# A change to a kernel

A Trainium2 kernel in Tile. Each change is traced through the code before it is run; then its result is given, and at the end why.

## The inputs

From the reference program:

~~~python
D_MODEL = 1024
BATCH = 1
SEQ = 512
DEPTH = 1
PLE_DIM = 256
N_HEADS = 8
HEAD_DIM = 64
N_KV_HEADS = 2
HEADS_PER_GROUP = N_HEADS // N_KV_HEADS
L_CMP = 32
D_STRIDE = 16
CMP_HIDDEN = 256
L_SLC = 64
N_SEL = 16
WINDOW = 512
Q_BLOCK = 128
N_BUCKETS = 32
MAX_EXACT = N_BUCKETS // 2
MAX_DISTANCE = 128
D_CONV = D_MODEL // 2
CONV_WIDTH = 31
D_FF = 2816
FFN_CONV_WIDTH = 3
EPS = 1e-6
NEG = -1e30
FORCE = 1e4
N_CONV_IN = 2 * D_CONV
N_Q = N_HEADS * HEAD_DIM
N_KV = 6 * N_KV_HEADS * HEAD_DIM
N_NSA_GATE = 3 * N_HEADS
N_MERGE = 2 * D_MODEL
N_IN = N_CONV_IN + N_Q + N_KV + N_NSA_GATE + N_MERGE
kernel_name = "hybrid_conformer_nsa_gated_block"
_first_inputs = setup_inputs
_narrow_inputs = setup_inputs
~~~

The reference program's inputs, by name, type and shape:

~~~text
x: float32 [1, 512, 1024]
p: float32 [1, 1, 512, 256]
rel_bias: float32 [32, 8]
norm_mix: float32 [1, 1024]
w_in: float32 [1, 1024, 4376]
conv_dw_w: float32 [1, 31, 512]
conv_dw_b: float32 [1, 512]
conv_ln_g: float32 [1, 512]
conv_ln_b: float32 [1, 512]
w_conv_out: float32 [1, 512, 1024]
cmp_pe_k: float32 [1, 32, 64]
cmp_pe_v: float32 [1, 32, 64]
w_ck1: float32 [1, 2048, 256]
w_ck2: float32 [1, 256, 64]
w_cv1: float32 [1, 2048, 256]
w_cv2: float32 [1, 256, 64]
w_attn_out: float32 [1, 512, 1024]
w_out: float32 [1, 1024, 1024]
norm_ffn: float32 [1, 1024]
w_up: float32 [1, 1024, 5632]
ffn_dw_w: float32 [1, 3, 5632]
ffn_dw_b: float32 [1, 5632]
w_down: float32 [1, 2816, 1024]
norm_ple: float32 [1, 1024]
w_ple_gate: float32 [1, 1024, 1024]
w_ple: float32 [1, 256, 1024]
norm_final: float32 [1024]
~~~

## The kernel

This version passes the check below. Parts that the changes do not touch are left out, as marked.

~~~python
import math
from contextlib import ExitStack
import numpy as np
import concourse.bass as bass
import concourse.tile as tile
from concourse import mybir
from concourse._compat import with_exitstack
F32 = mybir.dt.float32
F32R = mybir.dt.float32r
AF = mybir.ActivationFunctionType
ALU = mybir.AluOpType
AX = mybir.AxisListType
P = 128
S = 512
D = 1024
NT = S // P
KC = D // P
NH = 8
DH = 64
NG = 2
HPG = 4
NCMP = 31
L_CMP = 32
D_CONV = 512
CONV_W = 31
D_FF = 2816
NF = D_FF // P
PLE = 256
EPS = 1e-6
BIG = 1e30
ACT_SCALED = ((2,), (0,), (0, 1), (0, 1, 2))
N_BEFORE = 21
LATE = 2
PARTS = 2
X_AT = 6
CMP_AT = 9
Z_NAMES = "01cv2kKA3BCD"
SCORE_AT = {1: ((0, 1, 2, 3),), 2: ((0, 1), (2, 3)), 3: ((0, 1), (2,), (3,)), 4: ((0, 1), (2,), (3,), ())}
SCALE_AT = {1: ((0, 1, 2, 3),), 2: ((0, 1, 2, 3), ()), 3: ((0, 1), (2, 3), ()), 4: ((0, 2), (1, 3), (), ())}
CAT_WAIT = 1
TAPS_Z = (0.63, 0.63, 0.63, 0.63, 0.63, 0.63, 0.63, 0.63, 0.63, 0.63, 0.63, 0.71, 0.63, 0.63, 0.63, 0.63, 0.72, 0.72, 0.64, 0.7, 0.7, 0.7, 0.7, 0.7)
TAIL = (0, 0.41, 0.03, 0.41, 0.72, 0.86, 0.86, 0.72, 0.34, 0.36, 1.24, 0.86, 1.0, 0.86, 0.86, 0.86, 0.86, 0.86)
FILL = (2.0, 2.08, 2.08, 2.08, 2.08, 1.76, 1.8, 2.08, 1.29, 2.42, 2.42, 2.42, 2.42, 2.05, 2.09, 2.29, 1.86, 2.09)
N_STEPS = (1, 2, 3, 4)
ORDER = [(t, g, b) for t in (3, 2, 1, 0) for g in range(NG) for b in range(2)]
TAPS = (0.53, 0.94, 0.94, 0.94, 0.94, 0.9, 0.9, 0.9, 0.9, 2.1, 1.57, 2.63, 2.1, 0.7, 0.7, 0.7, 0.7, 0.74)
WARM = 3
WJ = 528
VL = 656
C_U = 0
C_Q = 1024
C_KV = 1536
C_NG = 2304
C_MG = 2328
def _t5_bucket(n):
    n = np.maximum(n, 0)
    nf = np.maximum(n, 16).astype(np.float32)
    large = 16 + (np.log(nf / np.float32(16)) / np.float32(math.log(8.0)) * np.float32(16)).astype(np.int32)
    return np.where(n < 16, n, np.minimum(large, 31))
def _constants():
    i = np.arange(VL)
    dist = 511 - i
    neg_onehot = np.zeros((33, VL), np.float32)
    bucket = np.where(dist >= 0, _t5_bucket(dist), 32)
    neg_onehot[bucket, i] = -1.0
    ident = np.eye(P, dtype=np.float32)
    cmask = (np.arange(P)[:, None] >= 16 * np.arange(8)[None, :] + 31).astype(np.float32)
    return neg_onehot, np.ascontiguousarray(np.concatenate([ident, cmask], axis=1))
@with_exitstack
def block_kernel(ctx: ExitStack, tc: tile.TileContext, x, p, rel_bias, norm_mix, w_in, conv_dw_w, conv_dw_b,
                 conv_ln_g, conv_ln_b, w_conv_out, cmp_pe_k, cmp_pe_v, w_ck1, w_ck2, w_cv1, w_cv2,
                 w_attn_out, w_out, norm_ffn, w_up, ffn_dw_w, ffn_dw_b, w_down, norm_ple, w_ple_gate,
                 w_ple, norm_final, neg_onehot, consts_in, out):
    nc = tc.nc
    pool = lambda name, bufs, **kw: ctx.enter_context(tc.tile_pool(name=name, bufs=bufs, **kw))
    cst = pool("cst", 1)
    sb = pool("sb", 1)
    psum = pool("psum", 1, space=bass.MemoryType.PSUM)
    dram = pool("dram", 1, space=bass.MemoryType.DRAM)
    PHASE_TAGS = (("A", "B", "VV", "W", "accX", "aT", "oT"),
                  ("x2", "hf", "ppT", "ple", "tt", "second", "gain"))
    phases = [tc.tile_pool(name=name, bufs=1, reuse_waits="tile") for name in ("mixers", "channels")]
    phase = [phases[0].__enter__(), None]
    def next_phase():
        phases[0].__exit__(None, None, None)
        phase[:] = None, ctx.enter_context(phases[1])
    ctx.enter_context(tc.manual_schedule())
    def ps(shape=(P, 512)):
        return psum.tile(list(shape), F32, name="ps", tag="ps", bufs=8)
    def work(name, shape, dtype=F32, tag=None, bufs=1):
        tag = tag or name
        home = next((p_ for p_, tags in zip(phase, PHASE_TAGS) if tag in tags), sb)
        return home.tile(list(shape), dtype, name=name, tag=tag, bufs=bufs)
    def f32(ap):
        return ap.bitcast(F32)
    def hi_of(dst, src, scale=1.0):
        nc.scalar.activation(dst, src, AF.Copy, scale=scale)
    def lo_of(dst, src, hi, engine=nc.vector):
        engine.tensor_tensor(dst, src, f32(hi), op=ALU.subtract)
    def cols(w, k0, nk, c0, n):
        return w[k0 * P:(k0 + nk) * P, c0:c0 + n].rearrange("(k p) n -> p k n", p=P)
    def mm_w(o, hl, j, cs, a_hi, a_lo, start, stop):
        nc.tensor.matmul(o, hl[:, 0, j, cs], a_hi, start=start, stop=False)
        nc.tensor.matmul(o, hl[:, 0, j, cs], a_lo, start=False, stop=False)
        nc.tensor.matmul(o, hl[:, 1, j, cs], a_hi, start=False, stop=stop)
    def mm_block(o, hl, j0, a, start):
        for k in range(4):
            nc.tensor.matmul(o, hl[:, 0, j0 + k, :], a[:, 0, k, :], start=start and k == 0, stop=False, skip_group_check=True)
            nc.tensor.matmul(o, hl[:, 0, j0 + k, :], a[:, 1, k, :], start=False, stop=False, skip_group_check=True)
            nc.tensor.matmul(o, hl[:, 1, j0 + k, :], a[:, 0, k, :], start=False, stop=k == 3, skip_group_check=True)
    def mm_a(o, a_hi, a_lo, w_hi, w_lo, start, stop):
        nc.tensor.matmul(o, a_hi, w_hi, start=start, stop=False)
        nc.tensor.matmul(o, a_hi, w_lo, start=False, stop=False)
        nc.tensor.matmul(o, a_lo, w_hi, start=False, stop=stop)
    pieces = []
    def z_piece(c0):
        pieces.append((("z", c0), [cols(w_in, 0, KC, c0, P)], KC, P, "whl"))
    def cmp_piece(kv, q):
        pieces.append((("cmp", kv, q), [cols((w_ck1, w_cv1)[kv], 4 * q, 4, 0, 256)], 4, 256, None))
    ple = {}
    def rows_pieces(name, w, ks):
        for n in range(2):
            for i in range(0, len(ks), 2):
                nk = len(ks[i:i + 2])
                pieces.append(((name, n, ks[i]), [cols(w, ks[i], nk, 512 * n, 512)], nk, 512, "whl"))
    def ple_piece(n):
        pieces.append((("ple", n), [cols(w_ple, 0, 2, 512 * n, 512)], 2, 512, "whl"))
    def glu_pieces(c):
        return [C_U + D_CONV + c * P, C_U + c * P]
    by_name = {"c": [C_KV], "v": [C_KV + P], "k": [C_KV + 2 * P], "K": [C_KV + 4 * P]}
    by_name.update({str(c): glu_pieces(c) for c in range(4)})
    by_name.update({"ABCD"[c]: [C_Q + c * P] for c in range(4)})
    Z_ORDER = [c0 for name in Z_NAMES for c0 in by_name[name]] + [C_MG + m * P for m in range(16)]
    CMP_AFTER = CMP_AT
    for i, c0 in enumerate(Z_ORDER):
        z_piece(c0)
        if CMP_AFTER <= i < CMP_AFTER + 8:
            cmp_piece((i - CMP_AFTER) // 4, (i - CMP_AFTER) % 4)
    MIX_ORDER = tuple((name, m2) for name in ("co", "ao") for m2 in range(4))
    for name, m2 in MIX_ORDER:
        w = w_conv_out if name == "co" else w_attn_out
        pieces.append(((name, m2), [cols(w, 0, 4, 256 * m2, 256)], 4, 256, "whl"))
    rows_pieces("out", w_out, list(range(KC)))
    def up_raw(f):
        pieces.append((("11raw", f), [cols(w_up, 0, KC, f * P, P)], KC, P, "first"))
        pieces.append((("22raw", f), [cols(w_up, 0, KC, (NF + f) * P, P)], KC, P, "second"))
    def up_sums(*names):
        for name, f in names:
            pieces.append(((name, f), None, 4 if name == "22" else KC, P, "add" if name in ("a", "b") else "sum"))
    FFN_GROUPS = ((0, 7), (7, 14), (14, NF))
    DOWN_IN = {f1 + 1: (f0, f1) for f0, f1 in FFN_GROUPS if f1 < NF}
    up_raw(0)
    up_sums(("a", 0), ("b", 0))
    up_raw(1)
    ple_piece(0)
    up_sums(("a", 1), ("11", 0), ("11", 1), ("t12", 0), ("t34", 0), ("b", 1), ("t12", 1), ("22", 0))
    for f in range(1, NF):
        if f + 1 < NF:
            up_raw(f + 1)
            up_sums(("a", f + 1), ("b", f + 1))
        if f + 2 < NF:
            up_sums(("11", f + 1))
        if f in DOWN_IN:
            f0, f1 = DOWN_IN[f]
            rows_pieces("down%d" % f0, w_down, list(range(f0, f1)))
        up_sums(("t34", f))
        if f + 2 < NF:
            up_sums(("t12", f + 1))
        if f + 2 == NF:
            up_sums(("11", f + 1))
        up_sums(("22", f))
        if f + 2 == NF:
            up_sums(("t12", f + 1))
    rows_pieces("down%d" % FFN_GROUPS[-1][0], w_down, list(range(*FFN_GROUPS[-1])))
    ple_piece(1)
    rows_pieces("gate", w_ple_gate, list(range(KC)))
    CUT = 4
    class Stream:
        limit, parts = CUT, 1
        adds = 1
        dmas = cuts = taken = raws = wholes = seconds = hls = call = 0
        def __init__(self):
            self.raw, self.hl, self.asked, self.stages = {}, {}, {}, []
            self.block, self.sums = {}, {}
            self.last, self.mark = None, work("mark", (P, 1))
        def pump(self, force=False, most=9):
            most += self.cuts
            while self.stages:
                self.work()
            while self.cuts < min(self.dmas, most) and (force or self.asked[self.cuts] < self.call):
                i = self.cuts
                key, _, a, b, tag = pieces[i]
                if tag in ("first", "second"):
                    self.blocks(key[1], self.raw[i], tag)
                    most += 1
                elif tag == "add":
                    if self.stages or not self.adds:
                        break
                    self.adds -= 1
                    self.add(*key)
                elif tag == "sum":
                    src, at = self.sums[key]
                    if self.hls >= self.limit or self.call < at:
                        break
                    hl = work("whl", (P, 2, a, b), F32R, tag="whl", bufs=CUT)
                    self.hl[i] = hl
                    self.cut(hl, src, a)
                    if key[0] == "22" and key[1] > 0:
                        self.last = f32(hl[:, 1, a - 1, b - 1:])
                    self.hls += 1
                    self.seconds -= key[0] == "22"
                    self.raws -= key[0] == "11"
                elif tag is not None:
                    if tag == "whl" and self.hls >= self.limit:
                        break
                    hl = work("whl", (P, 2, a, b), F32R, tag=tag, bufs=CUT if tag == "whl" else 1)
                    self.hl[i] = hl
                    self.cut(hl, self.raw[i], a)
                    if key == ("ple", 0):
                        self.last = f32(hl[:, 1, a - 1, b - 1:])
                    self.hls += tag == "whl"
                    self.raws -= key != ("ple", 0)
                self.cuts += 1
            while self.dmas < len(pieces):
                i = self.dmas
                key, srcs, a, b, tag = pieces[i]
                if tag in ("sum", "add"):
                    self.asked[i] = self.call
                    self.dmas += 1
                    continue
                if key == ("ple", 0):
                    ple[0] = work("ple", (P, NT, 512))
                    raw = ple[0][:, 2:4, :]
                else:
                    n, home, most = self.raws, "wraw", 2
                    if tag is None:
                        n, home = self.wholes, "pT"
                    elif tag == "second":
                        n, home = self.seconds, "second"
                        if key[1] > 1:
                            home, most = "second" if key[1] % 2 else "pT", 3 if 3 in hsum else n
                    if n == most:
                        break
                    raw = work("wraw", (P, a, b), tag=home, bufs=2)
                    self.raws += tag not in (None, "second")
                c = 0
                for src in srcs:
                    n = src.shape[-1]
                    nc.sync.dma_start(raw[:, :, c:c + n], src)
                    c += n
                self.raw[i], self.asked[i] = raw, self.call
                self.seconds += tag == "second"
                self.wholes += tag is None
                self.dmas += 1
            self.call += 1
        def blocks(self, f, raw, tag):
            for name, j in zip(("11", "21") if tag == "first" else ("12", "22"), (0, 4)):
                self.block[name, f] = raw[:, j:j + 4]
            if tag == "first":
                self.sums["11", f] = raw, self.call
            else:
                self.sums["22", f] = raw[:, 4:8], self.call
        def add(self, name, f):
            to = work("tt", (P, KC, P), tag="tt", bufs=3)
            at = lambda name: self.block[name, f]
            sub = lambda to, x_, y_: nc.gpsimd.tensor_tensor(to, x_, y_, op=ALU.subtract)
            if name == "a":
                t1, t2 = to[:, 0:4], to[:, 4:8]
                if self.last is not None:
                    nc.gpsimd.tensor_copy(self.mark, self.last)
                    self.last = None
                self.block["t2", f] = t2
                sub(t1, at("12"), at("11"))
                sub(t2, at("22"), t1)
                self.sums["t12", f] = to, self.call + 1
            else:
                sub(to[:, 4:8], at("21"), at("t2"))
                sub(to[:, 0:4], at("22"), at("12"))
                self.sums["t34", f] = to, self.call + 1
        def cut(self, hl, raw, a, engine=nc.vector):
            n = self.parts
            ks = [slice(a * j // n, a * (j + 1) // n) for j in range(n)]
            for j in range(n + 1):
                def stage(j=j):
                    if j < n:
                        hi_of(hl[:, 0, ks[j]], raw[:, ks[j]])
                    if j:
                        lo_of(hl[:, 1, ks[j - 1]], raw[:, ks[j - 1]], hl[:, 0, ks[j - 1]], engine)
                self.stages.append(stage)
            self.work()
        def work(self):
            if self.stages:
                self.stages.pop(0)()
        def take(self, *key):
            while pieces[self.taken][4] in ("first", "second", "add"):
                self.taken += 1
            i = self.taken
            assert pieces[i][0] == key, (pieces[i][0], key)
            if i >= self.cuts - 2:
                while self.stages:
                    self.work()
            self.taken += 1
            for _ in range(9):
                if self.cuts <= i:
                    self.pump(force=True)
                    while self.stages:
                        self.work()
            return self.hl[i] if pieces[i][4] is not None else self.raw[i]
        def done(self):
            self.hls -= 1
        def done_raw(self):
            self.wholes -= 1
    st = Stream()
    x_rows = x.rearrange("(t p) d -> t p d", p=P)
    xt = []
    def load_x(t):
        xt.append(work("xin", (P, D), tag="act", bufs=8))
        nc.sync.dma_start(xt[t], x_rows[t])
    def load_gain(g):
        gb = work("gain", (P, D), tag="gain") if phase[1] else work("gain", (P, D), tag="oT", bufs=2)
        nc.sync.dma_start(gb, bass.AP(tensor=g.tensor, offset=g.offset, ap=[[0, P], [1, D]]))
        return gb[:, 0:512], gb[:, 512:D]
    VNG = ((0, 3), (3, 3), (6, 2))
    vraw = work("vraw", (P, KC, 280), tag="B", bufs=2)
    def load_vng(k0, nk):
        nc.sync.dma_start(vraw[:, k0:k0 + nk, 0:P], cols(w_in, k0, nk, C_KV + 3 * P, P))
        nc.sync.dma_start(vraw[:, k0:k0 + nk, P:280], cols(w_in, k0, nk, C_KV + 5 * P, P + 24))
    grow = work("grow", (1, D), tag="act", bufs=8)
    nc.sync.dma_start(grow, norm_mix.unsqueeze(0))
    load_x(0)
    ci = cst.tile([P, P + 8], F32, name="ci")
    nc.sync.dma_start(ci, consts_in)
    ident = ci[:, :P]
    cmask = ci[:, P:P + 8]
    load_vng(*VNG[0])
    load_x(1)
    load_vng(*VNG[1])
    load_x(2)
    load_vng(*VNG[2])
    load_x(3)
    st.pump()
    sg = cst.tile([P, NT, 3 * NH], F32, name="sg")
    mhalf = cst.tile([P, 1], F32, name="mhalf")
    nc.gpsimd.memset(mhalf, -0.5)
    ones = work("ones", (1, P), tag="sc", bufs=2)
    nc.gpsimd.memset(ones, 1.0)
    gain = [ps(), ps()]
    for n in range(2):
        nc.tensor.matmul(gain[n], ones, grow[:, n * 512:(n + 1) * 512], start=True, stop=True)
    warm = ps()
    for _ in range(WARM):
        nc.tensor.matmul(warm[:, :P], ones, grow[:, 0:P], start=True, stop=True)
    nc.scalar.activation(sg[:, 0, 0:1], mhalf, AF.Sigmoid)
    class Norm:
        def __init__(self, row, gain):
            self.row, self.gain = row, gain
            self.ss = work("ss", (P, 3), tag="ss", bufs=8)
        def half(self, n):
            return self.row[:, n * 512:(n + 1) * 512]
        def square_sum(self, i, n):
            junk = work("junk", (P, 512), tag="tmp", bufs=3)
            nc.scalar.activation(junk, self.half(n), AF.Square, scale=D ** -0.5, accum_out=self.ss[:, i:i + 1])
        def first(self):
            self.square_sum(0, 0)
            nc.gpsimd.tensor_scalar(self.ss[:, 1:2], self.ss[:, 0:1], EPS, None, op0=ALU.add)
        def second(self):
            self.square_sum(2, 1)
            self.finish()
        def finish(self):
            ss = self.ss
            self.rs = work("rstd", (P, 1), tag="rstd", bufs=4)
            nc.gpsimd.tensor_tensor(self.rs, ss[:, 2:3], ss[:, 1:2], op=ALU.add)
            nc.gpsimd.tensor_tensor(self.rs, self.rs, mhalf, op=ALU.pow)
        def rows(self, halves=False):
            if halves:
                self.h = [work("hhalf", (P, 512), tag="S", bufs=8) for _ in range(2)]
            else:
                h = work("hrow", (P, 2, 512), tag="pT", bufs=2)
                self.h = [h[:, n] for n in range(2)]
            for n in range(2):
                nc.vector.scalar_tensor_tensor(self.h[n], self.half(n), self.rs, self.gain[n],
                                               op0=ALU.mult, op1=ALU.mult)
        def to_T(self, hT, t):
            for n in range(2):
                pt = ps((P, 4, P))
                for k in range(4):
                    nc.tensor.transpose(pt[:, k, :], self.h[n][:, k * P:(k + 1) * P], ident)
                ks, ts = slice(4 * n, 4 * n + 4), slice(t * P, (t + 1) * P)
                hi_of(hT[:, 0, ks, ts], pt)
                lo_of(hT[:, 1, ks, ts], pt, hT[:, 0, ks, ts])
    def vec_rows(name, parts):
        R = sum(a.shape[0] for a in parts)
# ... lines 393 to 397 left out
        v = cst.tile([P, R], F32, name=name)
        def turn():
            pt = ps((P, P))
            nc.tensor.transpose(pt[:, :R], nat[:R, :], ident[:R, :R])
            nc.vector.tensor_copy(v, pt[:, :R])
# ... lines 403 to 405 left out
    VV = work("VV", (P, NT, 2 * NG, 2, DH), F32R, tag="VV")
    vng_w, vng_o = [], {}
    def vng_cut(i, engine):
        k0, nk = VNG[i]
        hl = work("vhl", (P, 2, nk, 280), F32R, tag="whl", bufs=CUT)
        hi_of(hl[:, 0], vraw[:, k0:k0 + nk])
        engine.tensor_tensor(hl[:, 1], vraw[:, k0:k0 + nk], f32(hl[:, 0]), op=ALU.subtract)
        vng_w.append(hl)
        st.hls += 1
    def vng(t, *parts):
# ... lines 416 to 425 left out
        if 2 in parts:
# ... lines 427 to 429 left out
            lo_of(VV[:, t, :, 1, :], v, VV[:, t, :, 0, :])
    norms = [Norm(xt[t], gain) for t in range(NT)]
    def norm_in(t):
        norms[t].first()
        norms[t].second()
        norms[t].rows()
    rel = cst.tile([33, NH], F32, name="rel")
# ... lines 437 to 443 left out
    n0.first()
    h0 = work("hrow", (P, 2, 512), tag="pT", bufs=2)
    n0.h = [h0[:, n] for n in range(2)]
    nc.vector.tensor_tensor_reduce(n0.h[1], n0.half(1), n0.half(1), 1.0 / D, 0.0, op0=ALU.mult, op1=ALU.add,
# ... lines 448 to 454 left out
    norms[1].first()
    norms[1].second()
    norms[0].to_T(hT, 0)
    norms[1].rows()
    vng_cut(1, nc.vector)
    norms[2].first()
    norms[2].second()
    vng(0, 0)
    norms[1].to_T(hT, 1)
# ... lines 464 to 466 left out
    norms[3].first()
    norms[3].second()
    vng(0, 2)
    norms[2].to_T(hT, 2)
    norms[3].rows()
    vng(1, 0, 1, 2)
    norms[3].to_T(hT, 3)
    st.pump()
    vng(2, 0, 1, 2)
    turn_convw()
    turn_convv()
    vng(3, 0, 1, 2)
    half_gb = cst.tile([P, 8], F32, name="half_gb")
    nc.gpsimd.tensor_scalar(half_gb, convv[:, 4:12], 0.5, None, op0=ALU.mult)
    for _ in VNG:
        st.done()
    st.pump()
    W = work("W", (P, NH, WJ), tag="W")
    vdram = dram.tile([16, NH, VL], F32, name="vdram")
    def bias_table():
        vrow = work("vrow", (NH, VL), tag="act", bufs=8)
        for c0, c1 in ((0, 512), (512, VL)):
            pv = ps()
            nc.tensor.matmul(pv[:NH, :c1 - c0], rel, oh[:, c0:c1], start=True, stop=True)
            nc.scalar.activation(vrow[:, c0:c1], pv[:NH, :c1 - c0], AF.Copy)
        return vrow
    def bias_store(vrow):
        nc.sync.dma_start(vdram.rearrange("c h i -> h c i"), vrow.unsqueeze(1).to_broadcast([NH, 16, VL]))
    def bias_load():
        for a in range(0, P, 16):
            nc.sync.dma_start(W[a:a + 16], bass.AP(tensor=vdram.tensor, offset=vdram.offset + 127 - a,
                                                   ap=[[NH * VL - 1, 16], [VL, NH], [1, WJ]]))
            yield
    def z_chunk(c0, evac):
        st.pump()
        hl = st.take("z", c0)
        o = ps()
        for k in range(KC):
            mm_w(o, hl, k, slice(0, P), hT[:, 0, k, :], hT[:, 1, k, :], k == 0, k == KC - 1)
            if k % 2 == 1:
                st.work()
            yield
        st.done()
        evac(o)
    KQ = work("KQ", (P, 2, 2, NG, S), F32R, tag="B", bufs=2)
    QQ = work("QQ", (P, NH, S), F32R, tag="B", bufs=2)
    def k_evac(b, o):
        halves = (slice(0, DH), slice(DH, P))
        for g in range(NG):
            hi_of(KQ[halves[0], b, 0, g, :], o[halves[g], :])
        for g in range(NG):
            lo_of(KQ[halves[0], b, 1, g, :], o[halves[g], :], KQ[halves[0], b, 0, g, :])
        for part in range(2):
            for g in range(NG):
                hi_of(KQ[halves[1], b, part, g, :], f32(KQ[halves[0], b, part, g, :]))
    def q_evac(c, o):
        halves = (slice(0, DH), slice(DH, P))
        for r in range(2):
            hi_of(QQ[halves[0], 2 * c + r, :], o[halves[r], :], -0.125)
        for r in range(2):
            nc.vector.scalar_tensor_tensor(QQ[halves[1], 2 * c + r, :], o[halves[r], :], -0.125,
                                           f32(QQ[halves[0], 2 * c + r, :]), op0=ALU.mult, op1=ALU.subtract)
    KCt = cst.tile([P, 2, NG, 32], F32R, name="KCt")
    VC = cst.tile([32, NG, 2, DH], F32R, name="VC")
    nc.gpsimd.memset(f32(KCt), 0.0)
    nc.gpsimd.memset(f32(VC), 0.0)
    peT = cst.tile([P, 2, L_CMP], F32, name="peT")
    w2k = cst.tile([P, 2, 2, DH], F32, name="w2k")
    w2v = cst.tile([P, 2, DH], F32, name="w2v")
    def load_pe():
        pe_nat = work("pe_nat", (L_CMP, 2, NG, DH), tag="sc", bufs=2)
        for g in range(NG):
            nc.sync.dma_start(pe_nat[:, 0, g, :], cmp_pe_k)
            nc.sync.dma_start(pe_nat[:, 1, g, :], cmp_pe_v)
        return pe_nat
    def turn_pe(pe_nat):
        pe_ps = ps((P, 2, L_CMP))
        for kv in range(2):
            nc.tensor.transpose(pe_ps[:, kv, :], pe_nat[:, kv].rearrange("l g d -> l (g d)"), ident[:L_CMP, :L_CMP])
        nc.vector.tensor_copy(peT, pe_ps)
    def load_w2():
        for a in range(2):
            nc.sync.dma_start(w2k[:, :, a, :], w_ck2.rearrange("(k p) d -> p k d", p=P))
        nc.sync.dma_start(w2v, w_cv2.rearrange("(k p) d -> p k d", p=P))
    kpe, Xw = {}, {}
    def kpe_evac(kv, o):
        for ab in range(2):
            kp = work("kpe", (P, 512), tag="S", bufs=8)
            pe = peT[:, kv, 16 * ab:16 * ab + 16]
            nc.vector.tensor_tensor(kp.rearrange("p (c l) -> p c l", l=16), o.rearrange("p (c l) -> p c l", l=16),
                                    pe.unsqueeze(1).to_broadcast([P, 32, 16]), op=ALU.add)
            kpe[kv, ab] = kp
    def cmp_x(kv):
        Xw[kv] = []
        for ab in range(2):
            xa = work("X", (P, NG, S), tag="act", bufs=8)
            for g in range(NG):
                for r in range(2):
                    nc.sync.dma_start(xa[r * DH:(r + 1) * DH, g, 0:S - r], kpe[kv, ab][g * DH:(g + 1) * DH, r:S])
            Xw[kv].append(xa)
    hid_ps = {}
    def cmp_chunk(kv, q):
        if q == 0:
            hid_ps[kv] = [ps((P, NG, NCMP)) for _ in range(2)]
        st.pump()
        raw = st.take("cmp", kv, q)
        for jj in range(4):
# ... lines 574 to 581 left out
    def cmp_hidden(kv):
        hid[kv] = work("hid", (P, 2, 2 * NCMP), tag="sc", bufs=2)
        for hf in range(2):
            nc.scalar.activation(hid[kv][:, hf, :], hid_ps[kv][hf].rearrange("p g c -> p (g c)"), AF.Gelu_apprx_tanh)
    def cmp_k():
        o = ps((P, NG, NCMP))
        for hf in range(2):
            nc.tensor.matmul(o.rearrange("p g c -> p (g c)"), w2k[:, hf].rearrange("p a d -> p (a d)"),
                             hid[0][:, hf, :], start=hf == 0, stop=hf == 1)
        hi_of(KCt[:, 0, :, 0:NCMP], o)
        lo_of(KCt[:, 1, :, 0:NCMP], o, KCt[:, 0, :, 0:NCMP])
    def cmp_v():
        o = ps((NCMP, NG, DH))
        for g in range(NG):
            for hf in range(2):
                nc.tensor.matmul(o[:, g, :], hid[1][:, hf, g * NCMP:(g + 1) * NCMP], w2v[:, hf, :],
                                 start=hf == 0, stop=hf == 1)
        hi_of(VC[0:NCMP, :, 0, :], o)
        lo_of(VC[0:NCMP, :, 1, :], o, VC[0:NCMP, :, 0, :])
# ... lines 601 to 603 left out
    def gate_evac(c, o):
        s2[c] = work("s2", (P, 512), tag="tmp", bufs=3)
        nc.scalar.activation(s2[c], o, AF.Sigmoid)
    def conv_evac(c, o):
        while c >= 3 and len(conv_left(c - 3)):
            next(conv_pace.gen)
        a = work("aT", (P, CONV_W - 1 + S), tag="aT", bufs=3)
        nc.gpsimd.memset(a[:, :CONV_W - 1], 0.0)
        nc.vector.tensor_tensor(a[:, CONV_W - 1:], o, s2[c], op=ALU.mult)
        k = CONV_W - 1
        nc.scalar.activation(acc[:, c, :], a[:, k:k + S], AF.Identity, scale=convw[:, 4 * k + c:4 * k + c + 1],
                             bias=convv[:, c:c + 1])
        chains.append([(c, a, k) for k in range(CONV_W - 1)])
# ... lines 617 to 629 left out
    def conv_tail():
        pts, nrms, mvs, brs, ths = {}, {}, {}, {}, {}
        for s in range(NT + 2):
            t = s
            if t < NT:
                pts[t] = ps()
                for c in range(4):
# ... lines 637 to 642 left out
            t = s - 1
            if 0 <= t < NT:
                nrms[t] = work("nrm", (P, 512), tag="tmp", bufs=3)
                nb = work("bnb", (P, 1), tag="bnb", bufs=2)
# ... lines 647 to 651 left out
            t = s
            if t < NT:
                bst = work("bst", (P, 6), tag="bst", bufs=2)
                nc.vector.bn_stats(bst, pts[t])
# ... lines 656 to 673 left out
    def conv_left(c):
        return [1 for chain in chains for x_ in chain if x_[0] == c]
    mg = {}
    def mg_evac(m, o):
        if m % 2 == 0:
            mg[m // 2] = work("mg", (P, 2, 512), tag="act", bufs=8)
        nc.scalar.activation(mg[m // 2][:, m % 2, :], o, AF.Tanh, scale=0.5)
# ... lines 681 to 683 left out
    def part_hi(pt, n):
        n_pT[0] += 1
        if n_pT[0] % 3 == 0 and LATE == 2:
            a = work("pT", (P, 2, 512), F32R, tag="whl", bufs=CUT)
        else:
            a = work("pT", (P, 2, 512), F32R, tag="pT", bufs=2)
        hi_of(a[:n, 0, :], pt[:n])
        return a, lambda: lo_of(a[:n, 1, :], pt[:n], a[:n, 0, :])
    def pv_mm(po, v, a, n, start, stop):
        nc.tensor.matmul(po, v, a[:n, 0, :], start=start, stop=False)
        nc.tensor.matmul(po, v, a[:n, 1, :], start=False, stop=stop)
    def cmp_scores(t):
        n = 8 * t + 8
# ... lines 697 to 709 left out
    def cmp_probs(t):
        n = 8 * t + 8
        sc = sc_of[t]
        r = work("cr", (P, NH), tag="cr", bufs=2)
        nc.vector.tensor_reduce(r, sc[:, :, :n], axis=AX.X, op=ALU.add)
        nc.vector.reciprocal(r, r)
        nc.vector.tensor_tensor(r, r, sg[:, t, 0:3 * NH:3], op=ALU.mult)
        if t == 0:
            nc.vector.tensor_tensor(sc[:, :, :n], sc[:, :, :n], cmask.unsqueeze(1).to_broadcast([P, NH, n]), op=ALU.mult)
        nc.vector.tensor_tensor(sc[:, :, :n], sc[:, :, :n], r.unsqueeze(2).to_broadcast([P, NH, n]), op=ALU.mult)
    class Unit:
        def __init__(self, t, g, b):
            self.t, self.g, self.b, self.nk = t, g, b, (t + 1) * P
            self.m = work("am", (P, HPG), tag="am", bufs=4)
            self.sum = work("asum", (P, HPG), tag="asum", bufs=4)
            per = min(HPG, 512 // self.nk)
            self.n_s = HPG // per
            self.use_act = s_live[0] + self.n_s > 8
            if self.use_act:
                tiles = [work("S", (P, 2, 512), tag="act", bufs=8) for _ in range((self.n_s + 1) // 2)]
                halves = [x_[:, i, :] for x_ in tiles for i in range(2)]
            else:
                halves = [work("S", (P, 512), tag="S", bufs=8) for _ in range(self.n_s)]
                s_live[0] += self.n_s
            self.S = [halves[j // per][:, (j % per) * self.nk:(j % per + 1) * self.nk] for j in range(HPG)]
# ... lines 735 to 747 left out
        def expo(self, j):
            nc.scalar.activation(self.S[j], self.S[j], AF.Exp, scale=-1.0, bias=self.m[:, j:j + 1],
                                 accum_out=self.sum[:, j:j + 1])
        def ratio(self):
            self.r = work("ar", (P, HPG), tag="ar", bufs=4)
            s0 = self.g * HPG * 3 + 1 + self.b
            nc.vector.reciprocal(self.r, self.sum)
            nc.vector.tensor_tensor(self.r, self.r, sg[:, self.t, s0:s0 + 3 * HPG - 2:3], op=ALU.mult)
        def scale(self, j):
            if j in ACT_SCALED[self.t]:
                nc.scalar.activation(self.S[j], self.S[j], AF.Copy, scale=self.r[:, j:j + 1])
            else:
                nc.vector.tensor_scalar(self.S[j], self.S[j], self.r[:, j:j + 1], None, op0=ALU.mult)
        def turned(self, k):
            pt = ps()
            for j in range(HPG):
                nc.tensor.transpose(pt[:, j * P:(j + 1) * P], self.S[j][:, k * P:(k + 1) * P], ident)
            if k == self.t and not self.use_act:
                s_live[0] -= self.n_s
            return part_hi(pt, P)
        def pv(self, k, a):
            key = self.t, self.g
            first = key not in po_of
            if first:
                po_of[key] = ps()
            pv_mm(po_of[key], VV[:, k, self.b * NG + self.g].rearrange("p a d -> p (a d)"), a, P, first, False)
    s_live = [0]
    def cmp_turned(t, g):
        n = 8 * t + 8
        pt = ps()
        for j in range(HPG):
            nc.tensor.transpose(pt[:n, j * P:(j + 1) * P], sc_of[t][:, g * HPG + j, :n], ident)
        return part_hi(pt, n)
    def cmp_pv(t, g, a):
        n = 8 * t + 8
        pv_mm(po_of[t, g], VC[:n, g].rearrange("p a d -> p (a d)"), a, n, False, True)
    def o_evac(t, g):
        po = po_of[t, g]
        ts = slice(t * P, (t + 1) * P)
        tmp = work("otmp", (DH, 512), tag="tmp", bufs=3)
        nc.scalar.activation(tmp, po[DH:P, :], AF.Copy)
        for r in range(2):
            a = po[0:DH, :].rearrange("p (j q) -> p j q", q=P)[:, r::2, :]
            b_ = tmp.rearrange("p (j q) -> p j q", q=P)[:, r::2, :]
            nc.vector.tensor_tensor(oT[g][r * DH:(r + 1) * DH, :, ts], a, b_, op=ALU.add)
    def attention(order):
        units = [None] * len(order)
        cmp_seen, late = {}, []
        def step(place, fn=None):
            late.append(fn)
            yield place
            if len(late) > LATE:
                f = late.pop(0)
                if f:
                    f()
        def ahead(i):
            if i < len(order):
                units[i] = Unit(*order[i])
                t = order[i][0]
                if t not in cmp_seen:
                    cmp_seen[t] = i
                    cmp_scores(t)
        def close(i):
            if i < len(order):
                units[i].ratio()
                if cmp_seen[order[i][0]] == i:
                    cmp_probs(order[i][0])
# ... lines 815 to 824 left out
        exps = []
        for i, key in enumerate(order):
            t, g, b = key
            u = units[i]
            n = max(t + 1, N_STEPS[t])
# ... lines 830 to 832 left out
            for k in range(n):
                lo = fn = None
                if k <= t:
                    a, lo = u.turned(k)
                    fn = lambda u=u, k=k, a=a: u.pv(k, a)
                for unit, j in exps:
# ... lines 839 to 856 left out
                def fn(t=t, g=g, a=a):
                    cmp_pv(t, g, a)
                    o_evac(t, g)
# ... lines 860 to 862 left out
    class Pace:
        def __init__(self, gen, rate):
            self.gen, self.rate, self.credit, self.live = gen, rate, 0.0, True
        def __call__(self, n=1.0):
            self.credit += self.rate * n
            while self.live and self.credit >= 1:
                self.credit -= 1
                try:
                    next(self.gen)
                except StopIteration:
                    self.live = False
        def drain(self):
            while self.live:
                self.credit = 1
                self.rate = 0
                self()
    conv_pace = Pace(conv_steps(), 1.0)
    def run(gen):
        for _ in gen:
            conv_pace()
# ... lines 883 to 895 left out
    st.parts = PARTS
# ... lines 897 to 931 left out
    def part_conv():
        for c in range(4):
            hi_of(cat[:, 0, 0, c, :], acc[:, c, :])
            lo_of(cat[:, 0, 1, c, :], acc[:, c, :], cat[:, 0, 0, c, :])
    def mixer_out(name, kind, m2, done):
        st.pump()
        hl = st.take(name, m2)
        for mm in range(2):
# ... lines 940 to 948 left out
    def conv_done_(m, o):
        g_ = mg[m // 2][:, m % 2, :]
        nc.vector.scalar_tensor_tensor(g_, g_, 1.0, o, op0=ALU.add, op1=ALU.mult)
# ... lines 952 to 968 left out
    st.limit = CUT - 1 if LATE == 2 else CUT
# ... lines 970 to 977 left out
    st.limit, st.parts = CUT, 1
# ... lines 979 to 983 left out
    def attn_done(m, o):
        ysum[m] = work("t1", (P, 512), tag="S", bufs=8)
        nc.vector.scalar_tensor_tensor(ysum[m], mg[4 + m // 2][:, m % 2, :], 1.0, o, op0=ALU.add, op1=ALU.mult)
        nc.vector.tensor_tensor(ysum[m], ysum[m], mg[m // 2][:, m % 2, :], op=ALU.add)
    prows = []
    def load_p(tt):
        pr = work("prow", (P, 2, PLE), tag="tmp", bufs=3)
        nc.sync.dma_start(pr, p[2 * tt * P:2 * (tt + 1) * P, :].rearrange("(t p) e -> p t e", p=P))
        prows.append(pr)
    def p_parts(t):
        pt = ps((P, 2, P))
        for k in range(2):
            nc.tensor.transpose(pt[:, k, :], prows[t // 2][:, t % 2, k * P:(k + 1) * P], ident)
        ts = slice(t * P, (t + 1) * P)
        hi_of(ppT[:, 0, :, ts], pt)
        lo_of(ppT[:, 1, :, ts], pt, ppT[:, 0, :, ts])
    load_p(0)
    load_p(1)
    yT = {}
    for m2 in range(4):
        for _ in mixer_out("ao", 1, m2, attn_done):
            pass
        for m in (2 * m2, 2 * m2 + 1):
            yT[m] = work("y", (P, 2, 512), F32R, tag="act", bufs=8)
            hi_of(yT[m][:, 0], ysum[m], 0.5)
            nc.vector.scalar_tensor_tensor(yT[m][:, 1], ysum[m], 0.5, f32(yT[m][:, 0]), op0=ALU.mult, op1=ALU.subtract)
    next_phase()
    x2 = work("x2", (P, NT, D))
    ppT = work("ppT", (P, 2, 2, S), F32R)
    def rows_product(name, ks, a_of, done, late=None, filler=None, between=None, last=None, banks=None, order=range(NT),
                     cut_on=False):
        for n in range(2):
            o = [banks(n, t) if banks else ps() for t in range(NT)]
            def part(t, kk, hl):
                for j, k in enumerate(kk):
                    a_hi, a_lo = a_of(k, t)
                    mm_a(o[t], a_hi, a_lo, hl[:, 0, j, :], hl[:, 1, j, :], k == ks[0], k == ks[-1])
            hls = []
            for i in range(0, len(ks), 2):
                kk = ks[i:i + 2]
                st.pump()
                hl = st.take(name, n, ks[i])
                hls.append((kk, hl))
                if n == 0 or late is None:
                    for t in range(NT):
                        part(t, kk, hl)
                        if late is None and kk[-1] == ks[-1]:
                            done(t, n, o[t])
                        st.work()
                    st.done()
            if late is None:
                continue
            if n == 0:
                if name != "gate" and not cut_on:
                    st.pump()
                for t in range(NT):
                    done(t, n, o[t])
                    if name != "gate" and not cut_on and t == 1:
                        st.work()
                continue
            if between:
                between()
            before = None
            for t in order:
                if t == NT - 1 and last:
                    last(hls, o[t])
                    break
                for i, (kk, hl) in enumerate(hls):
                    part(t, kk, hl)
                    st.work()
                    if t == NT - 1:
                        st.done()
                        if i < 2 and not cut_on:
                            st.pump()
                    if cut_on and before is not None:
                        late(before, i)
                done(t, n, o[t])
                if cut_on:
                    st.pump(most=1 if t % 2 else 9)
                elif before is not None:
                    late(before)
                before = t
            if filler:
                filler()
            if not last and not cut_on:
                late(NT - 1)
    def ple_half(n):
        hl = st.take("ple", n)
        if n:
            ple[n] = work("ple", (P, NT, 512), tag="hf", bufs=7)
        for t in range(NT):
            ts = slice(t * P, (t + 1) * P)
            o = ps()
            for k in range(2):
                mm_a(o, ppT[:, 0, k, ts], ppT[:, 1, k, ts], hl[:, 0, k, :], hl[:, 1, k, :], k == 0, k == 1)
            nc.scalar.activation(ple[n][:, t, :], o, AF.Copy, scale=0.5)
        st.done()
    def residual(t, n, o, gain):
        xs = x2[:, t, n * 512:(n + 1) * 512]
        nc.vector.tensor_tensor(xs, o, xs, op=ALU.add)
        if gain is None:
            return
        if n == 0:
            norms[t] = Norm(x2[:, t, :], gain)
            norms[t].first()
        else:
            norms[t].second()
            if gain is not gain_f:
                norms[t].rows()
    hf, hsum = {}, {}
    EVERY = ("s1", "s2", "s3", "s4", "a22")
    def row_sums(t):
        if t < 2:
            return
        a11, a12, a21, a22 = *norms[t - 2].h, *norms[t].h
        s12, s34 = [work("hsum", (P, 2, 512), tag="pT", bufs=2) for _ in range(2)]
        s1, s2, s3, s4 = s12[:, 0], s12[:, 1], s34[:, 0], s34[:, 1]
        hsum[t] = s1, s2, s3, s4
        nc.vector.tensor_tensor(s1, a21, a22, op=ALU.add)
        st.work()
        nc.vector.tensor_tensor(s2, s1, a11, op=ALU.subtract)
        nc.vector.tensor_tensor(s3, a11, a21, op=ALU.subtract)
        nc.gpsimd.tensor_tensor(s4, a12, s2, op=ALU.subtract)
    def turn_halves(t, names):
        src_of = dict(zip(EVERY, (*hsum[t], norms[t].h[1]))) if t >= 2 else \
            dict(zip(("a11", "a12"), norms[t].h))
        for name in names if t >= 2 else ("a11", "a12"):
            src = src_of[name]
            if name not in hf:
                hf[name] = work("hf", (P, 2, 4, 256), F32R, tag="hf", bufs=7)
            pt = ps((P, 4, P))
            for k in range(4):
                nc.tensor.transpose(pt[:, k, :], src[:, k * P:(k + 1) * P], ident)
            ts = slice(t % 2 * P, t % 2 * P + P)
            hi_of(hf[name][:, 0, :, ts], pt)
            lo_of(hf[name][:, 1, :, ts], pt, hf[name][:, 0, :, ts])
    def fw(k, c):
        return ffnw[k // 2][:, (k % 2) * 44 + c:(k % 2) * 44 + c + 1]
    gates, values = [ps(), ps()], [ps(), ps()]
    LO, HI = slice(0, 256), slice(256, 512)
    act, first = {}, {}
    class Pair:
        def __init__(self, f):
            self.f, self.gate, self.value = f, gates[f % 2], values[f % 2]
            self.b1 = self.t12 = None
        def m1(self):
            self.first = ps()
            self.b1 = self.b1 or st.take("11", self.f)
            mm_block(self.first[:, LO], self.b1, 0, hf["a11"], True)
        def seed_value(self):
            nc.scalar.activation(self.value[:, HI], self.first[:, LO], AF.Copy)
        def seed_gate(self):
            nc.scalar.activation(self.gate[:, LO], self.first[:, LO], AF.Copy)
        def take_t12(self):
            if self.t12 is None:
                self.t12 = st.take("t12", self.f)
                return lambda: None
            return st.done
        def m5(self):
            used = self.take_t12()
            o = ps()
            mm_block(o[:, LO], self.t12, 0, hf["s1"], True)
            used()
            self.m5_ = work("m5", (P, 256), tag="sc", bufs=2)
            nc.scalar.activation(self.m5_, o[:, LO], AF.Copy)
        def m6(self):
            used = self.take_t12()
            mm_block(self.value[:, HI], self.t12, 4, hf["s2"], False)
            used()
            nc.scalar.activation(self.value[:, LO], self.value[:, HI], AF.Copy)
        def m2(self):
            mm_block(self.gate[:, LO], self.b1, 4, hf["a12"], False)
            st.done()
        def m7(self):
            self.t34 = st.take("t34", self.f)
            mm_block(self.value[:, HI], self.t34, 0, hf["s3"], False)
            nc.scalar.activation(self.gate[:, HI], self.value[:, HI], AF.Copy)
        def m3(self):
            b22 = st.take("22", self.f)
            mm_block(self.value[:, LO], b22, 0, hf["s4"], False)
            st.done()
        def m4(self):
            mm_block(self.gate[:, HI], self.t34, 4, hf["a22"], False)
            st.done()
        def taps(self, u, o, c):
            for k in (1, 0):
                d = 2 - k
                nc.vector.scalar_tensor_tensor(u[:, d:], o[:, :S - d], fw(k, c), u[:, d:], op0=ALU.mult, op1=ALU.add)
        def after(self):
            f, c = self.f, NF + self.f
            uv, ug = [work(name, (P, 512), tag="S", bufs=8) for name in ("uv", "ug")]
            v = self.value
            halves = lambda a: a.rearrange("p (h t) -> p h t", h=2)
            nc.vector.tensor_tensor(halves(v), halves(v), self.m5_.unsqueeze(1).broadcast_to((P, 2, 256)),
                                    op=ALU.add)
            yield
            yield
            yield
            nc.scalar.activation(ug, self.gate, AF.Identity, scale=fw(2, f), bias=fw(3, f))
            yield
            nc.scalar.activation(uv, v, AF.Identity, scale=fw(2, c), bias=fw(3, c))
            yield
            self.taps(ug, self.gate, f)
            yield
            self.taps(uv, v, c)
            nc.scalar.activation(self.gate, ug, AF.Gelu_apprx_tanh)
            yield
            o = uv if f + 1 in DOWN_IN or f >= NF - 2 else ps()
            nc.vector.tensor_tensor(o, self.gate, uv, op=ALU.mult)
            a = act[f] = work("a", (P, 2, 512), F32R, tag="act", bufs=8)
            hi_of(a[:, 0], o)
            yield
            lo_of(a[:, 1], o, a[:, 0])
    gain_f = load_gain(norm_ffn)
    for t in range(NT):
        p_parts(t)
    for t in range(NT):
        nc.sync.dma_start(x2[:, t, :], x_rows[t])
    pairs = {}
    def ready(t):
        norms[t].rows(halves=True)
        row_sums(t)
    def out_done(t, n, o):
        residual(t, n, o, gain_f)
        if n and t != 3:
            ready(t)
        if n and t == 0:
            st.adds = 2
    TURNS = {(0, 2): (0, ()), (2, 3): (2, ("s1", "s2")), (1, 2): (2, ("s3", "s4", "a22")), (1, 3): (1, ())}
    def out_late(t, i):
        if (t, i) in TURNS:
            turn_halves(*TURNS[t, i])
        if t == 1 and i != 2:
            st.pump(most=1)
    def before_last():
        ready(3)
        st.adds = len(pieces)
        ple_half(0)
        st.pump(most=1)
        pairs[0] = Pair(0)
        pairs[0].m1()
        turn_halves(3, ("s1",))
        st.work()
        pairs[0].seed_value()
        pairs[0].seed_gate()
        pairs[1] = Pair(1)
        pairs[1].m1()
        turn_halves(3, ("s2",))
        pairs[1].seed_value()
        pairs[1].seed_gate()
        st.pump(most=1)
    rows_product("out", list(range(KC)),
                 lambda k, t: (yT[k][:, 0, t * P:(t + 1) * P], yT[k][:, 1, t * P:(t + 1) * P]),
                 out_done, out_late, before_last,
                 banks=lambda n, t: (gates + values)[t] if n else ps(), order=(0, 2, 1, 3), cut_on=True)
    tails = []
    def step():
        for tail in list(tails):
            if next(tail, tails) is tails:
                tails.remove(tail)
    def slot(product, then=None, cut=True):
        product()
        if then:
            then()
        st.work()
        if cut:
            st.pump()
        step()
    def down(f0, f1, gain, *late, **kw):
        rows_product("down%d" % f0, list(range(f0, f1)),
                     lambda k, t: (act[k][:, 0, t * P:(t + 1) * P], act[k][:, 1, t * P:(t + 1) * P]),
                     lambda t, n, o: residual(t, n, o, gain), *late, **kw)
    def drain():
        while tails:
            step()
    for f in range(NF):
        this, coming = pairs[f], pairs.get(f + 1)
        if f == 0:
            slot(this.m5)
            turn_halves(3, ("s3",))
            slot(coming.m2)
            slot(this.m6)
            turn_halves(3, ("s4",))
            slot(this.m2)
            slot(this.m7)
            turn_halves(3, ("a22",))
            slot(coming.m5)
        else:
            cut = f not in DOWN_IN
            slot(this.m6, cut=cut)
            if f > 1:
                slot(this.m2, cut=cut and f + 1 < NF)
            else:
                step()
            if f + 1 < NF:
                coming = pairs[f + 1] = Pair(f + 1)
            if f in DOWN_IN:
                coming.b1 = st.take("11", f + 1)
                step()
                step()
                st.pump(most=1)
                step()
                st.work()
                drain()
                down(*DOWN_IN[f], None)
            if f + 2 < NF:
                slot(coming.m1)
            else:
                step()
            slot(this.m7)
            slot(coming.m5 if f + 2 < NF else coming.m1 if f + 1 < NF else this.m5)
        tails.append(this.after())
        slot(this.m3, coming.seed_value if 0 < f < NF - 1 else None)
        slot(this.m4, coming.seed_gate if 0 < f < NF - 1 else None)
    drain()
    gain_p = load_gain(norm_ple)
    hpT = [work("hpT", (P, 2, KC, P), F32R, tag="hf", bufs=7) for t in range(NT)]
    down(*FFN_GROUPS[-1], gain_p, lambda t: norms[t].to_T(hpT[t], 0), lambda: ple_half(1))
    gain_o = load_gain(norm_final)
    out_rows = out.rearrange("(t p) d -> t p d", p=P)
    sig = {}
    def gate(t, c0, c1, o):
        s_ = work("pg", (P, 512), tag="S", bufs=8)[:, :c1 - c0]
        nc.scalar.activation(s_, o, AF.Tanh, scale=0.5)
        nc.vector.scalar_tensor_tensor(s_, s_, 1.0, ple[c0 // 512][:, t, c0 % 512:c0 % 512 + c1 - c0], op0=ALU.add, op1=ALU.mult)
        nc.vector.tensor_tensor(x2[:, t, c0:c1], x2[:, t, c0:c1], s_, op=ALU.add)
    def gate_done(t, n, o):
        gate(t, n * 512, n * 512 + 512, o)
        if n == 0:
            norms[t] = Norm(x2[:, t, :], gain_o)
        else:
            norms[t].square_sum(2, 1)
            finish(t)
    def finish(t):
        norms[t].finish()
        nc.vector.tensor_tensor(x2[:, t, 512:], x2[:, t, 512:], gain_o[1], op=ALU.mult)
        nc.scalar.activation(x2[:, t, 0:512], x2[:, t, 0:512], AF.Copy, scale=norms[t].rs)
        nc.vector.tensor_scalar(x2[:, t, 512:], x2[:, t, 512:], norms[t].rs, None, op0=ALU.mult)
        nc.sync.dma_start(out_rows[t, :, 512:], x2[:, t, 512:])
        nc.sync.dma_start(out_rows[t, :, 0:512], x2[:, t, 0:512])
    def gate_last(hls, o):
        t = NT - 1
        ss = norms[t].ss
        for h in range(2):
            oh_ = o[:, 0:256] if h == 0 else ps((P, 256))
            for kk, hl in hls:
                for j, k in enumerate(kk):
                    ts, cs = slice(t * P, (t + 1) * P), slice(256 * h, 256 * h + 256)
                    mm_a(oh_, hpT[t][:, 0, k, :], hpT[t][:, 1, k, :], hl[:, 0, j, cs], hl[:, 1, j, cs], k == 0, k == KC - 1)
            c0 = 512 + 256 * h
            gate(t, c0, c0 + 256, oh_)
        for h in range(2):
            c0 = 512 + 256 * h
            junk = work("junk", (P, 512), tag="tmp", bufs=3)[:, :256]
            nc.scalar.activation(junk, x2[:, t, c0:c0 + 256], AF.Square, scale=D ** -0.5, accum_out=ss[:, 2 * h:2 * h + 1])
            if h == 0:
                nc.gpsimd.tensor_tensor(ss[:, 1:2], ss[:, 1:2], ss[:, 0:1], op=ALU.add)
        finish(t)
    def gate_first():
        for t in range(NT):
            norms[t].first()
            nc.vector.tensor_tensor(x2[:, t, 0:512], x2[:, t, 0:512], gain_o[0], op=ALU.mult)
    rows_product("gate", list(range(KC)),
                 lambda k, t: (hpT[t][:, 0, k, :], hpT[t][:, 1, k, :]), gate_done,
                 lambda t: None, None, gate_first, gate_last)
_INS = ["x", "p", "rel_bias", "norm_mix", "w_in", "conv_dw_w", "conv_dw_b", "conv_ln_g", "conv_ln_b", "w_conv_out",
        "cmp_pe_k", "cmp_pe_v", "w_ck1", "w_ck2", "w_cv1", "w_cv2", "w_attn_out", "w_out", "norm_ffn", "w_up",
        "ffn_dw_w", "ffn_dw_b", "w_down", "norm_ple", "w_ple_gate", "w_ple", "norm_final"]
_LAYERED = set(_INS) - {"x", "p", "rel_bias", "norm_final"}
def kernel(**inputs):
    import concourse.bacc as bacc
    from concourse.bass_utils import run_bass_kernel_spmd
    nc = bacc.Bacc("TRN2", target_bir_lowering=False, num_devices=1, dynamic_dma_scratch_size=1024)
    arrays, args = {}, {}
    for name in _INS:
# ... lines 1359 to 1365 left out
    for name, a in arrays.items():
        args[name[3:]] = nc.dram_tensor(name, a.shape, mybir.dt.from_np(a.dtype), kind="ExternalInput").ap()
    args["out"] = nc.dram_tensor("out_0", (S, D), F32, kind="ExternalOutput").ap()
# ... lines 1369 to 1373 left out
~~~

## The check

Each version is built for the chip and then run in the instruction-level simulator with its race detector on. The run must end, and the outputs must be finite and agree with the reference within bounds. A version can fail by a data race, a semaphore race, a deadlock, NaN or inf, wrong values, a read of memory that it has not written, or a refusal by the build. The simulator fills memory that was never written with NaN and refuses most reads of bytes that still belong to an earlier tile. Tile gives a tile its slot at its first write; tiles of one tag take their slots in the order in which the code first writes them, while other ready work may be reordered; a deadlock over slots is found when the kernel is built.

## Change 1, to the kernel above

~~~diff
--- before.py
+++ after.py
@@ -1100,8 +1100,11 @@
         s1, s2, s3, s4 = s12[:, 0], s12[:, 1], s34[:, 0], s34[:, 1]
         hsum[t] = s1, s2, s3, s4
         nc.vector.tensor_tensor(s1, a21, a22, op=ALU.add)
-        st.work()
+        if t == NT - 1:
+            st.pump(most=1)
         nc.vector.tensor_tensor(s2, s1, a11, op=ALU.subtract)
+        if t == NT - 1:
+            st.work()
         nc.vector.tensor_tensor(s3, a11, a21, op=ALU.subtract)
         nc.gpsimd.tensor_tensor(s4, a12, s2, op=ALU.subtract)
     def turn_halves(t, names):
@@ -1219,11 +1222,9 @@
         ready(3)
         st.adds = len(pieces)
         ple_half(0)
-        st.pump(most=1)
         pairs[0] = Pair(0)
         pairs[0].m1()
         turn_halves(3, ("s1",))
-        st.work()
         pairs[0].seed_value()
         pairs[0].seed_gate()
         pairs[1] = Pair(1)
~~~

### Trace

1. The diff, hunk by hunk.
- `row_sums`: for t = 3, `st.work()` after s1 becomes `st.pump(most=1)`, and a `st.work()` follows s2. For t = 2 the call disappears. It touches the stream counters, tags `whl`, `wraw`, `pT`, `second`, and the DMA queue.
- `before_last`: `st.pump(most=1)` after `ple_half(0)` goes, and so does `st.work()` after the s1 turn.

2. Stream state before t = 2. In the second half of "out", four pieces are taken without `done`, so `hls` = 4 = limit. The pumps then handle 11raw0 and 22raw0, and add a0 uses the initial `adds = 1`. `out_done` at t = 0 sets `st.adds = 2`, and the pump that follows does b0, 11raw1 and 22raw1, then stops at ("ple", 0) because `self.hls >= self.limit`. No stage is queued.

3. Does the t = 2 removal lose a lo half? With ple 0 blocked, the stage list is empty at `ready(2)`, so the old `st.work()` popped nothing. Any leftover would also be flushed by the next pump's `while self.stages`. Harmless.

4. The t = 3 trip, with before = 1. At i = 0, `done` gives `hls` 3 and the pump cuts ple 0 (hi). At i = 1, `st.work()` does its lo half and the pump performs add a1, leaving `adds` 0. At i = 2 there is no pump. At i = 3, `hls` = 1 after `done`; the pump cuts ("11", 0), so `hls` = 2 and `raws` falls from 2 to 1.

5. DMA part of that i = 3 pump. 11raw2 starts in `wraw`, so `raws` = 2. Next is 22raw2: tag "second", `key[1] > 1`, even, so `home, most = ... "pT", 3 if 3 in hsum else n`. `hsum[3]` does not exist yet, so `most = n` and the loop breaks. The 22raw2 load is still pending.

6. Now `ready(3)`. `row_sums(3)` executes `hsum[t] = s1, s2, s3, s4` first, then writes s1, which is the first write of s12. The new pump runs here. It flushes the lo half of ("11", 0) and cuts ("11", 1) with `hls` 2 below 4. No add is reached, so `adds` = 0 does not matter.

7. DMA part of the new pump. 22raw2 is next and 3 is in `hsum`, so `most` = 3. `seconds` is 2 (22raw0 and 22raw1, no "22" sum cut yet), so no break. `raw = work("wraw", (P, a, b), tag=home, bufs=2)` in tag `pT` is written by `nc.sync.dma_start`. That comes between the first write of s12 and that of s34, whose first write is s3.

8. Slots of `pT` (2). First writes run: s12(2), s34(2), s12(3), 22raw2, s34(3). The turns of t = 2 (s1, s2 in trip t = 1; s3, s4 in trip t = 3) free the first two. Then s12(3) holds one slot and 22raw2 the other. s34(3) needs one of them back.

9. Can s12(3) be released? Its readers include `nc.gpsimd.tensor_tensor(s4, a12, s2, ...)`. That instruction writes s4, which lies in s34(3). It needs the slot that waits for its own completion: a cycle.

10. Can 22raw2 be released instead? Its readers are add a2 on GpSimd and the sum ("22", 2), all written after s4 in code. The context is `tc.manual_schedule()`, and add a2 sits behind s4 on GpSimd; the Trainium skill gives strict FIFO for the GpSimd queue. The sum ("22", 2) is further back, after the products that need the s3 and s4 turns. This way out is closed too.

11. Was the earlier order free of this? There the pump after `ple_half(0)` came when s12(3) and s34(3) were both written. 22raw2 then waited only for s12(3), whose readers s4 and the s1, s2 turns need no later slot. The difference is exactly the moved pump.

12. Remaining places. `st.work()` after s2 does the lo half of ("11", 1), ahead of `pairs[1].m1()`. `ple_half(0)` takes a piece cut earlier, and `take("11", 0)` finds a finished pair. The removed calls leave no half unwritten.

13. Weighing: the cuts come out complete, but the slot cycle among s12(3), 22raw2 and s34(3) holds on any schedule that keeps the order of first writes. The build should find it as a deadlock, before any value is computed.

Verdict before the run: it deadlocks (chance of passing: 4 in 100).

### Result

The version deadlocked.

~~~text
DeadlockException: Deadlock detected!
Tile wraw_3765 (needed by I-3766, InstDMACopy from kernel.py::249) is waiting for a slot of tag 'wraw' (without tag= or offset=, a tile's tag is its name) of pool 'sb' (bufs=2); all of that tag's slots are held by wraw_3518, wraw_3742.
Tile hsum_3758 (needed by I-3770, InstTensorTensor from kernel.py::1109) is waiting for a slot of tag 'pT' of pool 'sb' (bufs=2); all of that tag's slots are held by hsum_3757, wraw_3763.
If the tiles on a line above must be live at the same time, raise bufs= for their tag or give some of them another tag.
  line 1370, in kernel: with tile.TileContext(nc) as tc:
~~~

## Trying a fix

Steps 7 to 10 found this: `hsum_3757` is s12(3), `wraw_3763` is 22raw2 holding the other `pT` slot, and `hsum_3758` is s34(3), needed by I-3770. `wraw_3765` is the next raw, queued behind. The load must stay shut until s34 is written.

~~~diff
--- before.py
+++ after.py
@@ -1099,5 +1099,4 @@
         s12, s34 = [work("hsum", (P, 2, 512), tag="pT", bufs=2) for _ in range(2)]
         s1, s2, s3, s4 = s12[:, 0], s12[:, 1], s34[:, 0], s34[:, 1]
-        hsum[t] = s1, s2, s3, s4
         nc.vector.tensor_tensor(s1, a21, a22, op=ALU.add)
         if t == NT - 1:
@@ -1108,4 +1107,5 @@
         nc.vector.tensor_tensor(s3, a11, a21, op=ALU.subtract)
         nc.gpsimd.tensor_tensor(s4, a12, s2, op=ALU.subtract)
+        hsum[t] = s1, s2, s3, s4
     def turn_halves(t, names):
         src_of = dict(zip(EVERY, (*hsum[t], norms[t].h[1]))) if t >= 2 else \
~~~

The moved pump now finds no 3 in `hsum` and stops its loads at 22raw2, so s34(3) takes the free `pT` slot. The last pump of `before_last` issues 22raw2, after the s1 and s2 turns; it needs only the slot of s12(3). The cuts keep their order, and the turns read `hsum` later. The risk is the load arriving one pump later, with the next raw behind it, but its blocks are first used several pumps on. Chance of passing: 91 in 100.

The patched version passed the check.

The run confirms that closing the load guard until s4 is written lets the build order the slots and the check pass; the patched version was not run on a chip. The patch cures the fault for the check. The moved pump keeps its cuts; 22raw2 and the raw behind it are loaded only by the last pump of `before_last`, so the earlier start of those loads is given up. No other printed place needs mending.

## Why change 1 failed

The deciding rule comes from the check's terms: a tag's slots go out in the written order of first writes, so a tile that waits for a slot is stuck when the release of every tile that holds one needs that tile or something that must come after it. The release of s12(3) needs s34(3) in the version before as well, through s4; that is safe while the other slot is left for s34(3), and the change gave that slot to 22raw2. Before the change, the pump that could load under `pT` stood after `ple_half(0)`, behind both tiles of `row_sums(3)`. The early storing of `hsum[t]` did no harm there, because no pump ran inside `row_sums`.

On a chip. The build stops while the instructions are being ordered, so no program exists and nothing reaches a chip.

The trace in hindsight. The forecast was right, for the right cause; steps 7 to 10 decided it.

Step 4 ends the trip too early, and so step 6 is false: the new pump "cuts ("11", 1) with `hls` 2 below 4". With t = 3 and `cut_on`, `st.pump(most=1 if t % 2 else 9)` runs after `done`, before the filler `before_last`. That pump cuts ("11", 1), raising `hls` to 3; the new one flushes the lo half of ("11", 1), not of ("11", 0), and cuts ("t12", 0), raising it to 4.

Step 12 is false likewise: the `st.work()` after s2 "does the lo half of ("11", 1)"; it does that of ("t12", 0).

Step 10 lists the readers of 22raw2 incompletely: add b2 reads it too, in `sub(to[:, 0:4], at("22"), at("12"))`, and it also stands behind s4 on GpSimd.

The slot cycle is unaffected. Step 7 stops at 22raw2; the same pump also asks for 11raw3, likely the tile of the message's `wraw` line, whose slot waits for add b1 to read 11raw1.

To carry over. When a call that may allocate from a shared tag is moved between the first writes of two tiles of that tag, list the tag's first writes in order, and at each one check that a slot is free or that some tile holding one can be released without the tile about to be written or anything that must follow it. A release may need a later tile as long as a slot is left for that tile. A guard such as a dictionary key must be checked against when it is set, not only what it names.
